# A change to a kernel

A Trainium2 kernel in raw Bass. Each change is traced through the code before it is run; then its result is given, and at the end why.

## The inputs

From the reference program:

~~~python
D_MODEL = 1024
BATCH = 1
SEQ = 256
DEPTH = 2
EPS = 1e-6
GRID_W = 64
D_MIX = D_MODEL
HEAD_DIM = 64
ATT_HEADS = (D_MIX // 2) // HEAD_DIM
ATT_KV_HEADS = 2
ATT_GROUP = ATT_HEADS // ATT_KV_HEADS
ATT_WIDTH = ATT_HEADS * HEAD_DIM
KV_WIDTH = ATT_KV_HEADS * HEAD_DIM
ATT_SCALE = HEAD_DIM ** -0.5
Q_BLOCK = 128
ROPE_THETA = 10000.0
ROPE_AXIS_DIM = HEAD_DIM // 2
HGRN_WIDTH = D_MIX // 4
HGRN_DK = 64
HGRN_DV = 64
HGRN_HEADS = HGRN_WIDTH // HGRN_DV
HGRN_CHUNK = 16
CONV_WIDTH = D_MIX - ATT_WIDTH - HGRN_WIDTH
CONV_KERNEL = 31
CONV_PAD = (CONV_KERNEL - 1) // 2
D_FF = 4 * D_MODEL
IN_COLS = ATT_WIDTH + 2 * KV_WIDTH + 5 * HGRN_WIDTH + 2 * CONV_WIDTH
N_A_LAYERS = DEPTH // 2
N_B_LAYERS = DEPTH - N_A_LAYERS
DN_ALPHA = (2.0 * DEPTH) ** 0.25
DN_BETA = (8.0 * DEPTH) ** -0.25
LN_EPS = 1e-5
HEAD_NORM_EPS = 1e-6
MIX_WIDTH = D_MODEL
MEM_LEN = 256
MEM_HEADS = 4
MEM_HEAD_DIM = D_MODEL // 16
MEM_WIDTH = MEM_HEADS * MEM_HEAD_DIM
GLA_HEADS = 4
GLA_GATE_RANK = 16
def setup_inputs(seed=0):
    out = dict(first_inputs(seed))
    for name, value in second_inputs(seed + 1).items():
        if name != "x":
            out[name + "_2"] = value
    return out
def setup_inputs(seed=0):
    import zlib
    import numpy as np
    out = dict(_drawn_inputs(seed))
    spreads = {}
    factors = {'q_norm': 5.952,
     'k_norm': 6.797,
     'conv_ln_b': 4.442,
     'a_b_gate_2': 8.0,
     'a_norm_g_2': 21.918}
    for name, (base, spread) in spreads.items():
        noise = np.random.default_rng([zlib.crc32(name.encode()), seed]).standard_normal(out[name].shape)
        drawn = base * np.exp(spread * noise) if base else spread * noise
        out[name] = jnp.asarray(drawn.astype(out[name].dtype))
    for name, factor in factors.items():
        out[name] = (out[name] * factor).astype(out[name].dtype)
    return out
~~~

## The kernel

This version passes the check below. Parts that the changes do not touch are left out, as marked.

~~~python
from contextlib import ExitStack
import numpy as np
import concourse.bass as bass
from concourse import mybir
F32 = mybir.dt.float32
BF16 = mybir.dt.bfloat16
F32R = mybir.dt.float32r
I32 = mybir.dt.int32
U32 = mybir.dt.uint32
ALU = mybir.AluOpType
ACT = mybir.ActivationFunctionType
AX = mybir.AxisListType
P = 128
LOW = 128
TOK = 256
TT = TOK // P
D = 1024
KT = D // P
DEPTH = 2
HP = 2048
SLOTS = 4
HEAD = 64
EPS = 1e-6
LN_EPS = 1e-5
HEADS = 4
LEVELS = 7
# ... lines 27 to 36 stand in the diff
MEM_H = 4
SLOT_H = 6
GROUPS = 3
DN_ALPHA = (2.0 * DEPTH) ** 0.25
# ... lines 41 to 62 left out
N_IN, N_OUT, N_UP, N_DOWN = 10, 4, 16, 16
N_FIRST = [N_IN + N_OUT + 1 + N_UP + N_DOWN + (1 if l == 0 else 0) for l in range(DEPTH)]
# ... lines 65 to 67 left out
HP_FIRST = [0, N_FIRST[0]]
HP_SHARED = sum(N_FIRST) + N_SECOND[0]
HP_SECOND = [sum(N_FIRST), HP_SHARED + N_SHARED]
HP_DENSE = [HP_SECOND[l] + N_MIX2[l] + N_OUT2[l] + N_WQ for l in range(DEPTH)]
# ... lines 72 to 97 left out
    def mark(self, ins, s=None, n=1):
        s = self.own if s is None else s
        self.count[s.name] = self.count.get(s.name, 0) + n
        ins.then_inc(s, n)
        return self.count[s.name]
    def step(self, ins, s=None):
        s = self.own if s is None else s
        self.eng.wait_ge(s, self.mark(ins, s))
def build(nc, stream, x_in, mem_in, const_in, par_in, lb_in, par2_in, wg2_in, mask_in, lev_in, rows_in, sk_in, diag_in, out):
    ctx = ExitStack()
    with ctx:
        sems = {}
        def sem(name):
            if name not in sems:
                sems[name] = ctx.enter_context(nc.semaphore(name))
            return sems[name]
        cursor = [(nc.sbuf_base + 63) // 64 * 64]
        end = nc.sbuf_usable_end // 64 * 64
        def at(name, shape, dt=F32, off=None):
            size = int(np.prod(shape[1:])) * (2 if dt == BF16 else 4)
            o = cursor[0] if off is None else off
            if off is None:
                cursor[0] += (size + 63) // 64 * 64
            assert o + size <= end, (name, o + size, end)
            return nc.alloc_sbuf_tensor_at(name, list(shape), dt, offset=o)
        RAW = at("raw", [P, SLOTS, HP])
        HI = [at(f"hi{i}", [P, HP], F32R) for i in range(SLOTS)]
        LO = [at(f"lo{i}", [P, HP + LOW // 2], F32R) for i in range(SLOTS)]
        cursor[0] += 192
        XH = at("xh", [P, KT, TOK], F32R)
        XL = at("xl", [P, KT, TOK], F32R)
# ... lines 129 to 131 left out
        SMALL = at("small", [P, 112])
# ... lines 133 to 136 left out
        LB = at("lb", [P, DEPTH, 2, 2, 2], off=end - 64 - 704 - 64)
# ... lines 138 to 140 left out
        MIXF = at("mixf", [P, KT, TOK], off=mix0)
        KS = at("ks", [P, 2, 2 * TOK])
        QS = at("qs", [P, 2, 2 * TOK])
        Q = at("q", [P, 2 * TOK])
        VR = at("vr", [P, TT, 256])
        GT = at("gt", [P, 2 * TOK])
        AC = at("ac", [P, 2 * TOK])
        EG = at("eg", [P, 2 * TOK])
        UP = at("up", [P, 2, TOK + 2 * CONV_PAD])
        W = at("w", [P, 2 * TOK])
        XX = at("xx", [P, 2, 2 * TOK])
# ... lines 152 to 161 stand in the diff
        QK2 = at("qk2", [P, 5, TOK])
        QK3 = at("qk3", [P, 5, TOK])
        LEV = at("lev", [P, LEVELS, 2, 64], off=top - 4 * LEVELS * 128)
        assert cursor[0] <= top - 4 * LEVELS * 128, (cursor[0], top)
        XS = at("xs", [P, TT, D], off=r1)
        PM = at("pm", [P, 3, 2, TOK], off=r1)
        PT = at("pt", [P, 2, 2, TOK], off=r1 + 6144)
# ... lines 169 to 178 left out
        def in_line(i):
            for l in range(DEPTH):
                h0, s0, d0 = HP_FIRST[l], HP_SECOND[l], HP_DENSE[l]
# ... lines 182 to 189 left out
        def low_part(i):
            c = 0 if in_line(i) else LOW // 4
            return LO[i % SLOTS][:, c:c + HP]
        def cst(name):
            a, b = CONST[name]
            return CST[:, a:b]
        def par(l, name, i=0, n=1):
            c = PAR[name][0] + i
            return PR[:, l, c:c + n]
        def flat(t):
            return t.rearrange("p a b -> p (a b)")
        def halves(t, m):
            return t.rearrange("p (b s m) -> p b s m", s=2, m=m)
        cursor[0] = mix0
# ... lines 204 to 209 left out
        both = cursor[0]
# ... lines 211 to 235 left out
        cursor[0] = both
# ... lines 237 to 247 left out
        cursor[0] = topk0
# ... lines 249 to 260 left out
        cursor[0] = cd0 + 16384
# ... lines 262 to 280 left out
        cursor[0] = x0 + AHEAD * slot
# ... lines 282 to 286 left out
        cursor[0] = hot0
        OB = [at(f"ob{i}", [P, UNIT, KEYS]) for i in range(HOT)]
        OA = [at(f"oa{i}", [P, UNIT, KEYS]) for i in range(HOT)]
        assert cursor[0] <= end
        tab = [nc.dram_tensor(f"gate_table{l}", [STORES, KEYS, KEYS * STORE], F32).ap() for l in range(DEPTH)]
# ... lines 292 to 298 stand in the diff
        bank_free = [sem(f"bank_free{i}") for i in range(4)]
        hi_ready, lo_ready, hp_used = sem("hi_ready"), sem("lo_ready"), sem("hp_used")
        read_out = [True] * N_HP
        for l in range(DEPTH):
            for i in range(N_DOWN - 4):
                read_out[HP_FIRST[l] + N_IN + N_OUT + 1 + N_UP + i] = False
            for i in range(N_DENSE):
                read_out[HP_DENSE[l] + i] = False
        def reads_before(i):
# ... lines 308 to 315 stand in the diff
            sp.dma_start(X[:], x_in.rearrange("(t p) d -> p t d", p=P)).then_inc(sem("x_loaded"), 16)
            for i in range(SLOTS):
                if i == 1:
                    sp.wait_ge(sem("x_loaded"), 16)
                sp.dma_start(RAW[:, i, :], stream[i]).then_inc(raw_loaded[i], 16)
            rounds = N_HP // SLOTS
            with sp.Fori(1, rounds) as g:
                for i in range(SLOTS):
                    sp.wait_ge(lo_ready, g * SLOTS + (i + 1 - SLOTS))
                    sp.dma_start(RAW[:, i, :], stream[g * SLOTS + i]).then_inc(raw_loaded[i], 16)
            for i in range(SLOTS * rounds, N_HP):
                sp.wait_ge(lo_ready, i + 1 - SLOTS)
                sp.dma_start(RAW[:, i % SLOTS, :], stream[i]).then_inc(raw_loaded[i % SLOTS], 16)
# ... lines 329 to 335 stand in the diff
                act.wait_ge(sem("nb_ready"), g + 1)
                if n >= 3:
                    act.wait_ge(sem("pt_done"), g - 2)
                for qt in range(2):
# ... lines 340 to 366 stand in the diff
                act.wait_ge(sem("pt_done"), g + 1)
                a.mark(act.activation(flat(PT[:, g % 2, :, :]), M[2][:], ACT.Copy), sem("pt_ready"))
                panel(n + 1)
                act.wait_ge(sem("pv_done"), g + 1)
                o = part(n)
                a.mark(act.activation(dst(n), M[3][o:o + 64, 0:256], ACT.Copy), sem("o_ready"))
            for n in range(heads):
# ... lines 374 to 376 left out
                    act.wait_ge(sem("pt_done"), g - 1)
                c = 16 + 8 * (g % 2)
                for qt in range(2):
                    ins = act.activation(PM[:, g % 2, qt, :], M[g % 2][:, 256 * qt:256 * qt + 256], ACT.Exp,
                                         scale=scale, bias=SMALL[:, c + 2 + qt:c + 3 + qt], accum_out=SMALL[:, c + 4 + qt:c + 5 + qt])
                a.mark(ins, sem("exp_ready"))
# ... lines 383 to 388 left out
            act.wait_ge(sem("o_ready"), g0 + heads)
        @block.scalar
        def _(act):
            a = Steps(act, sem("act_step"))
            nxt = [0]
# ... lines 394 to 411 left out
            def rstd(out_, in_, n, eps, signal=None):
                a.step(act.activation(out_, in_, ACT.Ln, scale=1.0 / n, bias=eps))
                a.step(act.activation(out_, out_, ACT.Exp, scale=-0.5), signal)
            def sigmoid(t, signal):
                a.step(act.activation(t, t, ACT.Ln, bias=1.0))
                a.mark(act.activation(t, t, ACT.Exp, scale=-1.0), signal)
# ... lines 418 to 434 left out
            for l in range(DEPTH):
                h0 = HP_FIRST[l]
# ... lines 437 to 443 left out
                else:
                    hi_to(h0 + 3)
                    act.wait_ge(hp_used, h0)
                xh_evict(2 * l, lambda k: par(l, "norm_mix", k))
                if l == 0:
# ... lines 449 to 460 stand in the diff
                    rstd(flat(QK3[:])[:, 512 * j:512 * j + n], M[2][:, 0:n], HEAD, EPS, sem("qrs_ready"))
                for u in range(N_IN):
# ... lines 463 to 473 stand in the diff
                        if l > 0:
                            act.wait_ge(sem("kvm_stored"), 32)
                        act.activation(QK[:, 4, :], b[:, 0:256], ACT.Copy)
# ... lines 477 to 484 left out
                    if u in (2, 3, 8):
                        evicted(act, i)
                        sigmoid(EG[:] if u == 8 else E[:, u - 2, :], sem("gates_ready"))
                    if u == 7:
                        qk_rstd(0)
                        qk_rstd(1)
                    if u == 8:
# ... lines 492 to 519 stand in the diff
                        a.mark(act.activation(flat(MEMH[:, 2 * kp:2 * kp + 2, :]), M[kp][:], ACT.Copy), sem("memh_ready"))
                h1 = h0 + N_IN + N_OUT + 1
# ... lines 522 to 540 left out
            for l in range(DEPTH):
# ... lines 542 to 611 left out
                            act.wait_ge(sem("pt_done"), g - 1)
# ... lines 613 to 615 left out
                        a.mark(ins, sem("exp_ready"))
                    def turned(n):
                        act.wait_ge(sem("pt_done"), 16 + n + 1)
                        a.mark(act.activation(flat(PT2[:, n % 2, :, :]), M[2][:], ACT.Copy), sem("pt_ready"))
                    def head_out(n):
                        act.wait_ge(sem("pv_done"), 16 + n + 1)
                        o = 64 * (n % 2)
                        a.mark(act.activation(MIX2[o:o + 64, 6 + n // 2, :], M[3][o:o + 64, 0:256], ACT.Copy), sem("o_ready"))
# ... lines 624 to 664 left out
                            act.wait_ge(sem("o_ready"), 16 + MEM_H)
# ... lines 666 to 792 left out
                        act.dma_start(ROWS[:], rows_in[2 * l + 1].partition_broadcast(P)).then_inc(sem("x_back"), 16)
                nxt[0] = d0 + N_DENSE
# ... lines 795 to 801 stand in the diff
                dve.wait_ge(sem("sc_done"), 8 * l + n + 1)
                v.step(dve.tensor_reduce(SMALL[:, c:c + 2], SB[n % 3][:].rearrange("p (q k) -> p q k", q=2), AX.X, ALU.max))
                v.step(dve.tensor_scalar(SMALL[:, c + 2:c + 4], SMALL[:, c:c + 2], -scale, None, ALU.mult), sem("nb_ready"))
            def head_scale(n):
                c = 16 + 8 * (n % 4)
                dve.wait_ge(sem("exp_ready"), 8 * l + n + 1)
                v.step(dve.reciprocal(SMALL[:, c + 6:c + 8], SMALL[:, c + 4:c + 6]))
                for qt in range(2):
                    ins = dve.tensor_scalar(PM[:, n % 3, qt, :], PM[:, n % 3, qt, :], SMALL[:, c + 6 + qt:c + 7 + qt], None, ALU.mult)
                v.step(ins, sem("sm_ready"))
            head_max(0)
# ... lines 813 to 824 stand in the diff
                c = 16 + 8 * (g % 2)
                dve.wait_ge(sem("sc_done"), g + 1)
                v.step(dve.tensor_reduce(SMALL[:, c:c + 2], M[g % 2][:].rearrange("p (q k) -> p q k", q=2), AX.X, ALU.max))
                v.step(dve.tensor_scalar(SMALL[:, c + 2:c + 4], SMALL[:, c:c + 2], -scale, None, ALU.mult), sem("nb_ready"))
            def head_scale(n):
                g = g0 + n
                c = 16 + 8 * (g % 2)
                dve.wait_ge(sem("exp_ready"), g + 1)
                v.step(dve.reciprocal(SMALL[:, c + 6:c + 8], SMALL[:, c + 4:c + 6]))
                for qt in range(2):
                    ins = dve.tensor_scalar(PM[:, g % 2, qt, :], PM[:, g % 2, qt, :], SMALL[:, c + 6 + qt:c + 7 + qt], None, ALU.mult)
                v.step(ins, sem("sm_ready"))
# ... lines 837 to 843 left out
        def _(dve):
            v = Steps(dve, sem("dve_step"))
            nxt = [0]
# ... lines 847 to 849 left out
            def lo_to(n):
                while nxt[0] < min(n, N_HP):
                    lo(nxt[0])
                    nxt[0] += 1
# ... lines 854 to 895 left out
            for l in range(DEPTH):
# ... lines 897 to 963 left out
                                         EG[:].rearrange("p (a t) -> p a t", a=2), ALU.mult), sem("up_ready"))
# ... lines 965 to 976 left out
                v.step(dve.tensor_tensor(flat(QK[:]), flat(QK[:]), flat(QK3[:]), ALU.add), sem("qk_ready"))
                dve.wait_ge(sem("hval_done"), 2 * STEPS * (l + 1))
                v.step(dve.tensor_copy(ACC[:], M[3][:]))
                v.mark(dve.tensor_tensor(XX[:, 0, :], ACC[:], ACC[:], ALU.mult), sem("hsq_ready"))
# ... lines 981 to 1028 stand in the diff
                        m = slice(2 * kp, 2 * kp + 2)
                        v.mark(dve.tensor_tensor(flat(MEML[:, m, :]), M[kp][:], flat(MEMH[:, m, :].bitcast(F32)), ALU.subtract), sem("meml_ready"))
                residual(h0 + N_IN)
# ... lines 1032 to 1082 left out
            for l in range(DEPTH):
# ... lines 1084 to 1124 left out
                    def head_max(n):
                        c = 16 + 8 * (n % 2)
                        dve.wait_ge(sem("sc_done"), 16 + n + 1)
                        v.step(dve.tensor_reduce(SMALL[:, c:c + 2], M[n % 2][:].rearrange("p (q k) -> p q k", q=2), AX.X, ALU.max))
                        v.step(dve.tensor_scalar(SMALL[:, c + 2:c + 4], SMALL[:, c:c + 2], -HEAD ** -0.5, None, ALU.mult), sem("nb_ready"))
                    def head_scale(n):
                        c = 16 + 8 * (n % 2)
                        dve.wait_ge(sem("exp_ready"), 16 + n + 1)
                        v.step(dve.reciprocal(SMALL[:, c + 6:c + 8], SMALL[:, c + 4:c + 6]))
                        for qt in range(2):
                            ins = dve.tensor_scalar(PM2[:, n % 2, qt, :], PM2[:, n % 2, qt, :], SMALL[:, c + 6 + qt:c + 7 + qt], None, ALU.mult)
                        v.step(ins, sem("sm_ready"))
# ... lines 1137 to 1166 left out
                def mix_low(a, b, n):
                    dve.wait_ge(sem(f"mix_high{l}"), n)
                    v.mark(dve.tensor_tensor(flat(XL[:, a:b, :]), flat(MIX2[:, a:b, :]), flat(XH[:, a:b, :].bitcast(F32)), ALU.subtract), sem(f"mix_low{l}"))
# ... lines 1170 to 1313 left out
                def lo_part(i, c):
                    part = slice(HP // 2 * c, HP // 2 * c + HP // 2)
# ... lines 1316 to 1356 left out
            v.step(dve.memset(SMALL[:, 45:46], 0.0), sem("x_final"))
        @block.gpsimd
# ... lines 1359 to 1379 stand in the diff
            pool.dma_start(memt_scr[1], turned[1]).then_inc(sem("memt_stored"), 16)
            pool.wait_ge(sem("memt_stored"), 32)
            for g in range(1, N_MEM):
# ... lines 1383 to 1390 stand in the diff
                    pool.dma_start(turned[j], memt_scr[j]).then_inc(sem("memt_loaded"), 16)
            for l in range(DEPTH):
                d0 = HP_DENSE[l]
                w0, s00 = d0 - N_WQ, PAIRS * l
                pool.wait_ge(lo_ready, w0 + 3)
                for i in range(w0 + 3, d0 + POOL_LO):
                    pool.wait_ge(hi_ready, i + 1)
                    pool.tensor_tensor(low_part(i), RAW[:, i % SLOTS, :], HI[i % SLOTS][:].bitcast(F32), ALU.subtract).then_inc(lo_ready, 1)
# ... lines 1399 to 1406 left out
        def _(pe):
# ... lines 1408 to 1472 left out
                def scores(n):
                    g = g0 + n
                    if n >= 2:
                        pe.wait_ge(sem("exp_ready"), g - 1)
                    for qt in range(2):
                        ins = pe.matmul(M[g % 2][:, 256 * qt:256 * qt + 256], q(n)[:, P * qt:P * qt + P], k(n), start=True, stop=True)
                    ins.then_inc(sem("sc_done"), 1)
# ... lines 1480 to 1486 left out
                        pe.wait_ge(sem("pt_ready"), g)
# ... lines 1488 to 1490 left out
                    ins.then_inc(sem("pt_done"), 1)
# ... lines 1492 to 1494 left out
                    pe.wait_ge(sem("pt_ready"), g + 1)
                    if n >= 1:
                        pe.wait_ge(sem("o_ready"), g)
# ... lines 1498 to 1500 left out
                    ins.then_inc(sem("pv_done"), 1)
# ... lines 1502 to 1505 left out
            for l in range(DEPTH):
# ... lines 1507 to 1510 left out
                def products(st):
# ... lines 1512 to 1517 left out
                    for d in range(2):
                        for ht in range(2):
                            for tt in range(TT):
                                for j in range(2):
# ... lines 1522 to 1527 left out
                                    elif tt == 0:
                                        key, query = c + P * d, c + P * (d if st == 0 else 1 - d)
                                        kt, qt = (ACC[o, key:key + P], Q[o, query:query + P]) if st == 0 else                                             (KS[o, d, key:key + P], QS[o, d, query:query + P])
# ... lines 1531 to 1556 left out
                def recurrence(st):
# ... lines 1558 to 1562 left out
                    if 5 <= st < 8:
                        j = st - 5
                        pe.wait_ge(sem("qsq_ready"), l + 1)
                        if j > 0:
                            pe.wait_ge(sem("qrs_ready"), 3 * l + j)
# ... lines 1568 to 1588 stand in the diff
                evicted(pe, h0)
                evicted(pe, h0 + 1)
                products(0)
# ... lines 1592 to 1599 left out
                for u in range(5, N_IN):
                    half(h0 + u, "cc", between=lambda c: within(u, c))
                for u in range(N_IN - 4, N_IN):
# ... lines 1603 to 1615 stand in the diff
                    if n >= 2:
                        pe.wait_ge(sem("pt_ready"), g - 1)
                    for kt in range(2):
# ... lines 1619 to 1652 stand in the diff
                        pe.wait_ge(sem("mixl_ready"), 2 * l + 2)
                        if l == 0:
                            pe.wait_ge(sem("memr_loaded"), 16)
                            for kp in range(4):
                                for j in range(2):
                                    for tt in range(TT):
# ... lines 1659 to 1665 stand in the diff
                with pe.Fori(0, N_UP // 4) as it:
                    for u in range(4):
# ... lines 1668 to 1732 left out
                    def scores(n):
                        if n >= 2:
                            pe.wait_ge(sem("exp_ready"), 16 + n - 1)
                        o = slice(64 * (n % 2), 64 * (n % 2) + 64)
                        for qt in range(2):
                            ins = pe.matmul(M[n % 2][:, 256 * qt:256 * qt + 256], QM[o, n // 2, P * qt:P * qt + P], KVL[o, 256 * (n // 2):256 * (n // 2) + 256],
                                            start=True, stop=True)
                        ins.then_inc(sem("sc_done"), 1)
                    def turn(n):
                        pe.wait_ge(sem("sm_ready"), 16 + n + 1)
                        if n >= 1:
                            pe.wait_ge(sem("pt_ready"), 16 + n)
                        for kt in range(2):
                            for qt in range(2):
                                ins = pe.transpose(M[2][:, 256 * kt + P * qt:256 * kt + P * qt + P], PM2[:, n % 2, qt, P * kt:P * kt + P], cst("ident"))
                        ins.then_inc(sem("pt_done"), 1)
                    def values(n):
                        pe.wait_ge(sem("pt_ready"), 16 + n + 1)
                        if n >= 1:
                            pe.wait_ge(sem("o_ready"), 16 + n)
# ... lines 1753 to 1756 left out
                        ins.then_inc(sem("pv_done"), 1)
# ... lines 1758 to 1787 left out
                            pe.wait_ge(sem("pt_ready"), 16 + MEM_H)
# ... lines 1789 to 1802 left out
                    pe.wait_ge(sem("o_ready"), 16 + MEM_H * (l + 1))
# ... lines 1804 to 1952 left out
def _wide_panels(w, order):
    k = w.shape[0] // 512
    return np.concatenate([w.reshape(k, 4, P, 2, 512)[a].transpose(2, 1, 0, 3) for a in order], 0).reshape(2 * k, P, HP)
# ... lines 1956 to 1980 left out
def _order_in():
    sizes = [512, 128, 128, 256, 256, 256, 256, 256, 256, 256]
    at = np.concatenate([[0], np.cumsum(sizes)])
    qa, ka, va, qh, ih, ff, fb, gh, ac, gc = [np.arange(at[n], at[n + 1]) for n in range(10)]
    heads = qa.reshape(8, HEAD)
    q = np.concatenate([heads[[c, c + 4]].reshape(-1) for c in range(4)])
# ... lines 1987 to 1993 stand in the diff
    f = lambda n: np.asarray(inp[n])
    parts = []
    wm = np.concatenate([_half_panels(w) for w in f("w_mem_kv_2")], 0)
# ... lines 1997 to 2003 stand in the diff
        if l == 0:
            parts.append(wm[1:2])
    par = np.concatenate([
        _columns(f("norm_mix")), _columns(f("norm_mlp")),
# ... lines 2008 to 2024 stand in the diff
    qk = np.arange(GLA_H * GLA_K).reshape(GLA_H, GLA_K)
# ... lines 2026 to 2052 left out
    rows = np.stack([np.stack([f(f"ln_{n}_g_2")[l], f(f"ln_{n}_b_2")[l]]) for l in range(DEPTH) for n in ("mix", "ffn")])
# ... lines 2054 to 2067 left out
    parts, par, lb = layout_first(inputs)
    more, par2, wg2, rows, keys = layout_second(inputs)
# ... lines 2070 to 2080 left out
~~~

## The check

Each version is built for the chip and then run in the instruction-level simulator with its race detector on. The run must end, and the outputs must be finite and agree with the reference within bounds. A version can fail by a data race, a semaphore race, a deadlock, NaN or inf, wrong values, a read of memory that it has not written, or a refusal by the build. The simulator fills memory that was never written with NaN and refuses most reads of bytes that still belong to an earlier tile. The race detector takes semaphore waits and drains, with what follows from them, as order. Queue order serves between TensorE's matmuls and transposes, except in the row-tile case below; on another engine it does not order a compute instruction's write after an earlier compute instruction's read, whatever the distance. It also counts as data races, when nothing orders them, two engines on one PSUM bank and 32-partition quadrant, reads included; two matmuls from different row tiles of one tiling mode into one bank and quadrant; and two Pool instructions in which different Q7 cores both read or both write the same 16 partitions, the cores being counted from each operand's start partition. A wait on an engine's compute instruction covers its earlier compute instructions. Most reads of SBUF or PSUM bytes last written under another tensor's name are refused, padding included.

## Change 1, to the kernel above

~~~diff
--- before.py
+++ after.py
@@ -27,10 +27,7 @@
 STEPS = LEVELS + 2
 CONV_K = 31
 DIAGS = 18
-DIAGS_LATER = 22
-PE_TAPS = DIAGS + DIAGS_LATER
-POOL_TAPS = 2 * CONV_K - PE_TAPS
-TAPS_AT = [6, 7, 7, 7, 7, 6]
+TAPS_AT = [6, 4, 3, 4, 4, 4, 6]
 CONV_PAD = 15
 D_FF = 4096
 GLA_H, GLA_K, GLA_V, GLA_C = 4, 96, 192, 64
@@ -152,10 +149,10 @@
         TB = at("tb", [P, 2 * TOK])
         ACC = at("acc", [P, 2 * TOK])
         SCN = at("scn", [P, 2 * TOK])
-        DG2 = at("dg2", [P, DIAGS_LATER, P], off=cursor[0])
+        DG2 = at("dg2", [P, CONV_K - DIAGS, 2, 64], off=cursor[0])
         TOT = [at("tot0", [P, 2, TOK]), at("tot1", [P, 2, TOK // 2])]
         SS = at("ss", [P, 2, 2, 512])
-        DG = at("dg", [P, DIAGS, P])
+        DG = at("dg", [P, DIAGS, 2, 64])
         QK = at("qk", [P, 5, TOK])
         VA = at("va", [P, TT, P])
         r1 = cursor[0]
@@ -292,7 +289,7 @@
         x_scr = nc.dram_tensor("x_scratch", [P, TT, D], F32).ap()
         PS = [ctx.enter_context(nc.psum_tensor(f"lin{i}", [P, 512], F32)) for i in range(4)]
         M = [ctx.enter_context(nc.psum_tensor(f"m{i}", [P, 512], F32)) for i in range(4)]
-        SB, TB2, OB2 = [M[0], M[1], PS[0]], [PS[2], PS[3]], [M[2], M[3]]
+        SB, TB2, OB2, CV = [M[0], M[1], PS[0]], [PS[2], PS[3]], M[3], [PS[1], M[2]]
         mem_scr = nc.dram_tensor("mem_kv_scratch", [DEPTH, P, 1024], F32).ap()
         memt_scr = nc.dram_tensor("mem_turned_scratch", [2, P, KT * TOK], F32R).ap()
         raw_loaded = [sem(f"raw_loaded{i}") for i in range(SLOTS)]
@@ -308,8 +305,6 @@
             return sum(read_out[j] for j in range(i % 4, i, 4))
         def evicted(eng, i, it=0):
             eng.wait_ge(bank_free[i % 4], reads_before(i) + 1 + it)
-        def tap_product(i):
-            return (EG, AC)[i % 4 // 2][:, 256 * (i % 2):256 * (i % 2) + 256]
         block = ctx.enter_context(nc.Block())
         @block.sync
         def _(sp):
@@ -329,7 +324,7 @@
             sp.wait_ge(sem("x_final"), 1)
             sp.dma_start(out.rearrange("(t p) d -> p t d", p=P), X[:]).then_inc(sem("out_stored"), 16)
             sp.wait_ge(sem("out_stored"), 16)
-        def eight_heads_act(act, a, l, extra, between):
+        def eight_heads_act(act, a, l, gates):
             def exps(n):
                 g = 8 * l + n
                 c = 16 + 8 * (n % 4)
@@ -340,27 +335,28 @@
                     ins = act.activation(PM[:, n % 3, qt, :], SB[n % 3][:, 256 * qt:256 * qt + 256], ACT.Exp, scale=HEAD ** -0.5,
                                          bias=SMALL[:, c + 2 + qt:c + 3 + qt], accum_out=SMALL[:, c + 4 + qt:c + 5 + qt])
                 a.mark(ins, sem("exp_ready"))
-            def out_(n):
-                act.wait_ge(sem("pv_done"), 8 * l + n + 1)
-                o = 64 * (n // 4)
-                a.mark(act.activation(MIXF[o:o + 64, n % 4, :], OB2[n % 2][o:o + 64, 0:256], ACT.Copy), sem("o_ready"))
+            def turned(n):
+                act.wait_ge(sem("pt_done"), 8 * l + n + 1)
+                if n >= 2:
+                    act.wait_ge(sem("pv_done"), 8 * l + 2 * (n // 2))
+                a.mark(act.activation(flat(PT[:, n % 2, :, :]), TB2[n % 2][:], ACT.Copy), sem("pt_ready"))
+            def out_(p):
+                act.wait_ge(sem("pv_done"), 8 * l + 2 * p + 2)
+                a.mark(act.activation(MIXF[:, p, :], OB2[:, 256 * (p % 2):256 * (p % 2) + 256], ACT.Copy), sem("o_ready"), 2)
             exps(0)
             exps(1)
-            extra(-1)
-            for n in range(8):
-                g = 8 * l + n
-                act.wait_ge(sem("pt_done"), g + 1)
-                if n >= 2:
-                    act.wait_ge(sem("pv_done"), g - 1)
-                a.mark(act.activation(flat(PT[:, n % 2, :, :]), TB2[n % 2][:], ACT.Copy), sem("pt_ready"))
-                if n + 2 < 8:
-                    exps(n + 2)
-                extra(n)
-                if n >= 1:
-                    out_(n - 1)
-                between(n)
-            out_(7)
-            act.wait_ge(sem("o_ready"), 8 * l + 8)
+            gates()
+            exps(2)
+            for p in range(4):
+                turned(2 * p)
+                if p < 3:
+                    exps(2 * p + 3)
+                turned(2 * p + 1)
+                if p < 2:
+                    exps(2 * p + 4)
+                if p >= 1:
+                    out_(p - 1)
+            out_(3)
         def attention_act(act, a, g0, heads, scale, dst, part, PM=PM, PT=PT, between=lambda n: None, panel=lambda n: None):
             def tail(n):
                 g = g0 + n
@@ -449,12 +445,6 @@
                     hi_to(h0 + 3)
                 else:
                     mem_evict(1)
-                def products(n0, n1):
-                    act.wait_ge(sem("up_ready"), l + 1)
-                    for i in range(n0, n1):
-                        if i >= 4:
-                            act.wait_ge(sem("tap_added"), POOL_TAPS * l + i - 3)
-                        a.mark(act.activation(tap_product(i), UP[:, 1, i:i + TOK], ACT.Copy, scale=par(l, "cw", CONV_K + i)), sem("tap_made"))
                 def qk_rstd(j):
                     n = 512 if j < 2 else 256
                     act.wait_ge(sem("qss_done"), 3 * l + j + 1)
@@ -463,11 +453,10 @@
                     hi_to(h0 + u + 4)
                     i = h0 + u
                     if u == 1:
-                        act.dma_start(flat(DG[:]), diag_in[l][:, 0:P * DIAGS]).then_inc(sem("diag_loaded"), 16)
+                        act.dma_start(DG[:].rearrange("p i c m -> p (i c m)"), diag_in[l][:, 0:P * DIAGS]).then_inc(sem("diag_loaded"), 16)
                     if u == 9:
-                        products(0, 4)
                         act.wait_ge(sem("hval_done"), 2 * STEPS * (l + 1))
-                        act.dma_start(flat(DG2[:]), diag_in[l][:, P * DIAGS:P * PE_TAPS]).then_inc(sem("more_diags_loaded"), 16)
+                        act.dma_start(DG2[:].rearrange("p i c m -> p (i c m)"), diag_in[l][:, P * DIAGS:P * CONV_K]).then_inc(sem("more_diags_loaded"), 16)
                     act.wait_ge(hp_used, i + 1)
                     b = PS[i % 4]
                     if u == 4:
@@ -492,28 +481,21 @@
                         qk_rstd(2)
                 evicted(act, h0 + 9)
                 hi_to(h0 + N_IN + N_OUT)
-                products(4, 6)
-                def more_products(n):
-                    if n < 0:
-                        a.step(act.activation(SCN[:], GT[:], ACT.Exp, scale=-1.0))
-                        sigmoid(SCN[:], sem("scn_ready"))
-                        act.wait_ge(sem("hss_done"), l + 1)
-                        rstd(TB[:], M[3][:], HEAD, EPS, sem("hrs_ready"))
-                    elif n < 2:
-                        products(6 + 8 * n, 14 + 8 * n)
-                def conv_silu(n):
-                    if n == 4:
-                        act.wait_ge(sem("cvar_done"), l + 1)
-                        rstd(XX[:, 1, 0:256], PS[1][:, 256:512], 256, EPS, sem("crs_ready"))
-                    elif n == 5:
-                        act.wait_ge(sem("cy_ready"), l + 1)
-                        a.step(act.activation(EG[:], AC[:], ACT.Exp, scale=-1.0))
-                        sigmoid(EG[:], sem("ceg_ready"))
-                    elif n == 6:
-                        act.wait_ge(sem("mix_ready"), l + 1)
-                        a.mark(act.activation(flat(XH[:, 4:8, :]), flat(MIXF[:, 4:8, :]), ACT.Copy), sem("mixh_ready"))
-                eight_heads_act(act, a, l, more_products, conv_silu)
-                a.step(act.activation(flat(XH[:, 0:4, :]), flat(MIXF[:, 0:4, :]), ACT.Copy), sem("mixh_ready"))
+                def gates():
+                    a.step(act.activation(SCN[:], GT[:], ACT.Exp, scale=-1.0))
+                    sigmoid(SCN[:], sem("scn_ready"))
+                    act.wait_ge(sem("hss_done"), l + 1)
+                    rstd(TB[:], M[3][:], HEAD, EPS, sem("hrs_ready"))
+                eight_heads_act(act, a, l, gates)
+                act.wait_ge(sem("o_ready"), 8 * l + 8)
+                a.mark(act.activation(flat(XH[:, 0:4, :]), flat(MIXF[:, 0:4, :]), ACT.Copy), sem("mixh_ready"))
+                act.wait_ge(sem("cvar_done"), l + 1)
+                rstd(XX[:, 1, 0:256], M[1][:, 0:256], 256, EPS, sem("crs_ready"))
+                act.wait_ge(sem("cy_ready"), l + 1)
+                a.step(act.activation(EG[:], AC[:], ACT.Exp, scale=-1.0))
+                sigmoid(EG[:], sem("ceg_ready"))
+                act.wait_ge(sem("mix_ready"), l + 1)
+                a.mark(act.activation(flat(XH[:, 4:8, :]), flat(MIXF[:, 4:8, :]), ACT.Copy), sem("mixh_ready"))
                 if l == 0:
                     for kp in range(4):
                         act.wait_ge(sem("mt_done"), kp + 1)
@@ -795,7 +777,7 @@
                 hi_to(d0 + N_DENSE + 2)
                 act.wait_ge(sem("ln_var"), 2 * l + 2)
                 rstd(SMALL[:, 60:62], SMALL[:, 56:60].rearrange("p (t k) -> p t k", k=2)[:, :, 1], 1, LN_EPS, sem("ln_rstd"))
-        def eight_heads_dve(dve, v, l, between):
+        def eight_heads_dve(dve, v, l, recurrent):
             scale = HEAD ** -0.5
             def head_max(n):
                 c = 16 + 8 * (n % 4)
@@ -813,12 +795,13 @@
             head_max(1)
             head_scale(0)
             head_max(2)
-            for n in range(8):
-                if n + 1 < 8:
-                    head_scale(n + 1)
-                between(n)
-                if n + 3 < 8:
-                    head_max(n + 3)
+            head_scale(1)
+            head_max(3)
+            recurrent()
+            for n in range(2, 8):
+                head_scale(n)
+                if n + 2 < 8:
+                    head_max(n + 2)
         def attention_dve(dve, v, g0, heads, scale, PM=PM, between=lambda n: None):
             def head_max(n):
                 g = g0 + n
@@ -981,48 +964,44 @@
                 def mix_low(a, b, n):
                     dve.wait_ge(sem("mixh_ready"), n)
                     v.step(dve.tensor_tensor(flat(XL[:, a:b, :]), flat(MIXF[:, a:b, :]), flat(XH[:, a:b, :].bitcast(F32)), ALU.subtract), sem("mixl_ready"))
-                def other_outputs(n):
-                    if n in (0, 4):
-                        lo_to(h0 + N_IN + N_OUT - (n == 0))
-                    if n == 1:
-                        dve.wait_ge(sem("hrs_ready"), l + 1)
-                        v.step(dve.tensor_tensor(SCN[:], SCN[:], GT[:], ALU.mult))
-                        for ht in range(2):
-                            c = slice(256 * ht, 256 * ht + 256)
-                            v.step(dve.scalar_tensor_tensor(out=ACC[:, c], in0=ACC[:, c], scalar=par(l, "ng", ht), in1=TB[:, c],
-                                                            op0=ALU.mult, op1=ALU.mult))
-                        v.step(dve.tensor_tensor(flat(MIXF[:, 4:6, :]), ACC[:], SCN[:], ALU.mult))
-                    elif n == 2:
-                        dve.wait_ge(sem("taps_done"), l + 1)
-                        dve.wait_ge(sem("tap_added"), POOL_TAPS * (l + 1))
-                        v.step(dve.tensor_scalar(AC[:, 0:256], PS[1][:, 0:256], par(l, "cb", 0), None, ALU.add), sem("cy0_ready"))
-                        v.step(dve.scalar_tensor_tensor(out=AC[:, 256:512], in0=PS[1][:, 256:512], scalar=par(l, "cb", 1), in1=W[:, 256:512],
-                                                        op0=ALU.add, op1=ALU.add), sem("cy0_ready"))
-                    elif n == 3:
-                        dve.wait_ge(sem("csum_done"), l + 1)
-                        for ct in range(2):
-                            c = slice(256 * ct, 256 * ct + 256)
-                            v.step(dve.scalar_tensor_tensor(out=W[:, c], in0=PS[1][:, 0:256], scalar=-1.0 / 256, in1=AC[:, c], op0=ALU.mult, op1=ALU.add))
-                            v.step(dve.tensor_tensor(EG[:, c], W[:, c], W[:, c], ALU.mult), sem("csq_ready"))
-                    elif n == 5:
-                        dve.wait_ge(sem("crs_ready"), l + 1)
-                        for ct in range(2):
-                            c = slice(256 * ct, 256 * ct + 256)
-                            v.step(dve.scalar_tensor_tensor(out=W[:, c], in0=W[:, c], scalar=par(l, "lng", ct), in1=XX[:, 1, 0:256],
-                                                            op0=ALU.mult, op1=ALU.mult))
-                            ins = dve.tensor_scalar(AC[:, c], W[:, c], par(l, "lnb", ct), None, ALU.add)
-                            if ct == 0:
-                                v.step(ins)
-                            else:
-                                v.step(ins, sem("cy_ready"))
-                    elif n == 6:
-                        dve.wait_ge(sem("ceg_ready"), l + 1)
-                        v.step(dve.tensor_tensor(flat(MIXF[:, 6:8, :]), AC[:], EG[:], ALU.mult), sem("mix_ready"))
-                    elif n == 7:
-                        mix_low(4, 8, 2 * l + 1)
+                def recurrent_output():
+                    dve.wait_ge(sem("hrs_ready"), l + 1)
+                    v.step(dve.tensor_tensor(SCN[:], SCN[:], GT[:], ALU.mult))
+                    for ht in range(2):
+                        c = slice(256 * ht, 256 * ht + 256)
+                        v.step(dve.scalar_tensor_tensor(out=ACC[:, c], in0=ACC[:, c], scalar=par(l, "ng", ht), in1=TB[:, c],
+                                                        op0=ALU.mult, op1=ALU.mult))
+                    v.step(dve.tensor_tensor(flat(MIXF[:, 4:6, :]), ACC[:], SCN[:], ALU.mult))
                 lo_to(h0 + N_IN + N_OUT - 2)
-                eight_heads_dve(dve, v, l, other_outputs)
-                mix_low(0, 4, 2 * l + 2)
+                eight_heads_dve(dve, v, l, recurrent_output)
+                mix_low(0, 4, 2 * l + 1)
+                dve.wait_ge(sem("taps_done"), 2 * (l + 1))
+                for ct in range(2):
+                    for r in range(2):
+                        o = 64 * (r if ct == 0 else 1 - r)
+                        ins = dve.tensor_scalar(AC[o:o + 64, 256 * ct:256 * ct + 256], CV[r][o:o + 64, 0:256], par(l, "cb", ct)[o:o + 64], None, ALU.add)
+                        v.mark(ins, sem("cy0_ready"))
+                dve.wait_ge(sem("cy0_ready"), 4 * (l + 1))
+                dve.wait_ge(sem("csum_done"), l + 1)
+                for ct in range(2):
+                    c = slice(256 * ct, 256 * ct + 256)
+                    v.step(dve.scalar_tensor_tensor(out=W[:, c], in0=M[0][:, 0:256], scalar=-1.0 / 256, in1=AC[:, c], op0=ALU.mult, op1=ALU.add))
+                    v.step(dve.tensor_tensor(EG[:, c], W[:, c], W[:, c], ALU.mult), sem("csq_ready"))
+                dve.wait_ge(sem("crs_ready"), l + 1)
+                for ct in range(2):
+                    c = slice(256 * ct, 256 * ct + 256)
+                    v.step(dve.scalar_tensor_tensor(out=W[:, c], in0=W[:, c], scalar=par(l, "lng", ct), in1=XX[:, 1, 0:256],
+                                                    op0=ALU.mult, op1=ALU.mult))
+                    ins = dve.tensor_scalar(AC[:, c], W[:, c], par(l, "lnb", ct), None, ALU.add)
+                    if ct == 0:
+                        v.step(ins)
+                    else:
+                        v.step(ins, sem("cy_ready"))
+                dve.wait_ge(sem("ceg_ready"), l + 1)
+                v.step(dve.tensor_tensor(flat(MIXF[:, 6:8, :]), AC[:], EG[:], ALU.mult), sem("mix_ready"))
+                mix_low(4, 8, 2 * l + 2)
+                dve.wait_ge(lo_ready, h0 + N_IN + N_OUT)
+                nxt[0] = h0 + N_IN + N_OUT
                 if l == 0:
                     for kp in range(4):
                         dve.wait_ge(sem("memh_ready"), kp + 1)
@@ -1359,21 +1338,15 @@
         def _(pool):
             pool.wait_ge(sem("x_loaded"), 16)
             pool.dma_start(LEV[:], lev_in).then_inc(sem("lev_loaded"), 16)
-            def add_products(l):
-                sums = W[:, 256:512]
-                for i in range(POOL_TAPS):
-                    n = POOL_TAPS * l + i
-                    pool.wait_ge(sem("tap_made"), n + 1)
-                    if i == 0:
-                        ins = pool.tensor_copy(sums, tap_product(i))
-                    else:
-                        pool.wait_ge(sem("tap_added"), n)
-                        ins = pool.tensor_tensor(sums, sums, tap_product(i), ALU.add)
-                    ins.then_inc(sem("tap_added"), 1)
+            def out_low(l):
+                for i in range(HP_FIRST[l] + N_IN + 2, HP_FIRST[l] + N_IN + N_OUT):
+                    pool.wait_ge(hi_ready, i + 1)
+                    pool.wait_ge(lo_ready, i)
+                    pool.tensor_tensor(low_part(i), RAW[:, i % SLOTS, :], HI[i % SLOTS][:].bitcast(F32), ALU.subtract).then_inc(lo_ready, 1)
             pool.wait_ge(sem("hval_done"), 2 * STEPS)
             pool.dma_start(MEMR[:], mem_in.rearrange("(t p) d -> p t d", p=P)).then_inc(sem("memr_loaded"), 16)
             turned = [t[:].rearrange("p k t -> p (k t)") for t in (MEMH, MEML)]
-            add_products(0)
+            out_low(0)
             pool.wait_ge(sem("memh_ready"), 4)
             pool.dma_start(memt_scr[0], turned[0]).then_inc(sem("memt_stored"), 16)
             pool.wait_ge(sem("meml_ready"), 4)
@@ -1383,8 +1356,8 @@
                 if g == 1:
                     pool.wait_ge(hp_used, HP_MEM[1] - 4)
                 elif g == 2:
-                    add_products(1)
-                    pool.wait_ge(sem("mixl_ready"), 3)
+                    out_low(1)
+                    pool.wait_ge(sem("mixl_ready"), 4)
                 else:
                     pool.wait_ge(sem("gon_ready"), 4)
                 for j in range(2):
@@ -1568,21 +1541,24 @@
                         over_heads(j, "blk", "qss_done")
                 done = [0]
                 def taps(k):
-                    for n in range(done[0], done[0] + TAPS_AT[k]):
-                        if n == 0:
+                    for i in range(done[0], done[0] + TAPS_AT[k]):
+                        if i == 0:
                             pe.wait_ge(sem("diag_loaded"), 16 * (l + 1))
-                        if n == DIAGS:
+                        if i == DIAGS:
                             pe.wait_ge(sem("more_diags_loaded"), 16 * (l + 1))
-                        ct, i = (0, n) if n < CONV_K else (1, n - CONV_K + POOL_TAPS)
-                        ins = pe.matmul(PS[1][:, 256 * ct:256 * ct + 256], DG[:, n, :] if n < DIAGS else DG2[:, n - DIAGS, :], UP[:, ct, i:i + TOK],
-                                        start=(n == 0), stop=(i == CONV_K - 1), skip_group_check=True)
-                    if n == PE_TAPS - 1:
-                        ins.then_inc(sem("taps_done"), 1)
+                        for ct in range(2):
+                            for r in range(2):
+                                p, o = slice(64 * r, 64 * r + 64), 64 * (r if ct == 0 else 1 - r)
+                                taps_i = DG[p, i, ct, :] if i < DIAGS else DG2[p, i - DIAGS, ct, :]
+                                ins = pe.matmul(CV[r][o:o + 64, 0:256], taps_i, UP[p, ct, i:i + TOK], start=(i == 0), stop=(i == CONV_K - 1),
+                                                skip_group_check=True)
+                                if i == CONV_K - 1 and ct == 1:
+                                    ins.then_inc(sem("taps_done"), 1)
                     done[0] += TAPS_AT[k]
-                def over_channels(ready, src, c0, done):
-                    pe.wait_ge(sem(ready), 2 * (l + 1))
+                def over_channels(ready, src, bank, done):
+                    pe.wait_ge(sem(ready[0]), ready[1] * (l + 1))
                     for ct in range(2):
-                        ins = pe.matmul(PS[1][:, c0:c0 + 256], cst("ones"), src[:, 256 * ct:256 * ct + 256], start=(ct == 0), stop=(ct == 1))
+                        ins = pe.matmul(bank[:, 0:256], cst("ones"), src[:, 256 * ct:256 * ct + 256], start=(ct == 0), stop=(ct == 1))
                     ins.then_inc(sem(done), 1)
                 for u in range(5):
                     half(h0 + u, "rr" if u == 0 else "cr" if u == 4 else "cc", inst=2 * l if u == 0 else None)
@@ -1603,13 +1579,16 @@
                     evicted(pe, h0 + u)
                 pe.wait_ge(sem("up_ready"), l + 1)
                 pe.wait_ge(sem("qk_ready"), l + 1)
-                def scores(n):
-                    part, g = slice(64 * (n // 4), 64 * (n // 4) + 64), 8 * l + n
-                    if n >= 3:
-                        pe.wait_ge(sem("exp_ready"), g - 2)
+                def scores(p):
+                    if p >= 1:
+                        pe.wait_ge(sem("exp_ready"), 8 * l + 2 * p - 1)
                     for qt in range(2):
-                        ins = pe.matmul(SB[n % 3][:, 256 * qt:256 * qt + 256], QK[part, n % 4, P * qt:P * qt + P], QK[part, 4, :], start=True, stop=True)
-                    ins.then_inc(sem("sc_done"), 1)
+                        for r in range(2):
+                            rows = slice(64 * r, 64 * r + 64)
+                            ins = pe.matmul(SB[(2 * p + r) % 3][:, 256 * qt:256 * qt + 256], QK[rows, p, P * qt:P * qt + P], QK[rows, 4, :],
+                                            start=True, stop=True)
+                            if qt == 1:
+                                ins.then_inc(sem("sc_done"), 1)
                 def turn(n):
                     g = 8 * l + n
                     pe.wait_ge(sem("sm_ready"), g + 1)
@@ -1619,34 +1598,33 @@
                         for qt in range(2):
                             ins = pe.transpose(TB2[n % 2][:, 256 * kt + P * qt:256 * kt + P * qt + P], PM[:, n % 3, qt, P * kt:P * kt + P], cst("ident"))
                     ins.then_inc(sem("pt_done"), 1)
-                for n in range(3):
-                    scores(n)
+                def pair_values(p):
+                    pe.wait_ge(sem("pt_ready"), 8 * l + 2 * p + 2)
+                    if p >= 2:
+                        pe.wait_ge(sem("o_ready"), 8 * l + 2 * p - 2)
+                    elif p == 0:
+                        pe.wait_ge(sem("hrs_ready"), l + 1)
+                    for kt in range(2):
+                        for r in range(2):
+                            o = slice(64 * r, 64 * r + 64)
+                            ins = pe.matmul(OB2[o, 256 * (p % 2):256 * (p % 2) + 256], VA[:, kt, o], PT[:, r, kt, :], start=(kt == 0), stop=(kt == 1),
+                                            skip_group_check=True)
+                            if kt == 1:
+                                ins.then_inc(sem("pv_done"), 1)
+                scores(0)
                 pe.wait_ge(sem("hsq_ready"), l + 1)
                 pe.matmul(M[3][:], cst("blk"), XX[:, 0, :], start=True, stop=True).then_inc(sem("hss_done"), 1)
                 taps(0)
-                turn(0)
-                for n in range(8):
-                    g, o = 8 * l + n, 64 * (n // 4)
-                    if n + 1 < 8:
-                        turn(n + 1)
-                    if n < 3:
-                        taps(1 + 2 * n)
-                    if n + 3 < 8:
-                        scores(n + 3)
-                    if n < 2:
-                        taps(2 + 2 * n)
-                    elif n == 2:
-                        over_channels("cy0_ready", AC, 0, "csum_done")
-                    elif n == 3:
-                        over_channels("csq_ready", EG, 256, "cvar_done")
-                    pe.wait_ge(sem("pt_ready"), g + 1)
-                    if n >= 2:
-                        pe.wait_ge(sem("o_ready"), g - 1)
-                    elif n == 1:
-                        pe.wait_ge(sem("hrs_ready"), l + 1)
-                    for kt in range(2):
-                        ins = pe.matmul(OB2[n % 2][o:o + 64, 0:256], VA[:, kt, o:o + 64], PT[:, n % 2, kt, :], start=(kt == 0), stop=(kt == 1))
-                    ins.then_inc(sem("pv_done"), 1)
+                scores(1)
+                taps(1)
+                for p in range(4):
+                    turn(2 * p)
+                    turn(2 * p + 1)
+                    if p + 2 < 4:
+                        scores(p + 2)
+                    taps(2 + p)
+                    pair_values(p)
+                taps(6)
                 pe.wait_ge(sem("mixl_ready"), 2 * l + 1)
                 for u in range(N_OUT):
                     if u == 2:
@@ -1659,7 +1637,11 @@
                                         k = 2 * kp + j
                                         ins = pe.transpose(M[kp][:, 256 * j + P * tt:256 * j + P * tt + P], MEMR[:, tt, P * k:P * k + P], cst("ident"))
                                 ins.then_inc(sem("mt_done"), 1)
-                    wide(h0 + N_IN + u, h0 + N_IN, u % 2, XH, XL, 4 - 4 * (u // 2), u < 2, u >= 2)
+                    wide(h0 + N_IN + u, h0 + N_IN, u % 2, XH, XL, 4 * (u // 2), u < 2, u >= 2)
+                    if u == 0:
+                        over_channels(("cy0_ready", 4), AC, M[0], "csum_done")
+                    elif u == 1:
+                        over_channels(("csq_ready", 2), EG, M[1], "cvar_done")
                 h1 = h0 + N_IN + N_OUT + 1
                 mem_panel(2 * l)
                 transposes(1 + 2 * l, XS2, lambda: pe.wait_ge(sem("rows_ready"), 2 * l + 2), 2)
@@ -1987,7 +1969,9 @@
     return np.concatenate([ih, qh, ff, fb, ka, va, q, ac, gc, gh])
 def _order_out():
     heads = np.arange(512).reshape(8, HEAD)
-    return np.concatenate([heads[[c, c + 4]].reshape(-1) for c in range(4)] + [np.arange(512, 1024)])
+    return np.concatenate([heads[[c, c + 4]].reshape(-1) for c in range(4)] + [np.arange(512, 896), np.arange(960, 1024), np.arange(896, 960)])
+def _swapped(v):
+    return v[:, np.concatenate([np.arange(128), np.arange(192, 256), np.arange(128, 192)])]
 def _columns(v):
     return v.reshape(v.shape[0], -1, P).transpose(0, 2, 1)
 def layout_first(inp):
@@ -1997,7 +1981,7 @@
     oi, oo = _order_in(), _order_out()
     for l in range(DEPTH):
         parts.append(_half_panels(f("w_in")[l][:, oi]))
-        parts.append(_wide_panels(f("w_out")[l][oo], (1, 0)))
+        parts.append(_wide_panels(f("w_out")[l][oo], (0, 1)))
         parts.append(wm[2 * l:2 * l + 1])
         parts.append(_half_panels(f("w_mlp_in")[l]))
         parts.append(_wide_panels(f("w_mlp_out")[l], range(8)))
@@ -2008,17 +1992,17 @@
         np.tile(f("q_norm"), (1, 2))[:, :, None], np.tile(f("k_norm"), (1, 2))[:, :, None],
         _columns(f("hgrn_norm")),
         f("conv_w").reshape(DEPTH, CONV_K, 2, P).transpose(0, 3, 2, 1).reshape(DEPTH, P, 62),
-        _columns(f("conv_b")), _columns(f("conv_ln_g")), _columns(f("conv_ln_b"))], axis=2)
+        _columns(_swapped(f("conv_b"))), _columns(_swapped(f("conv_ln_g"))), _columns(_swapped(f("conv_ln_b")))], axis=2)
     lb = np.stack([f("hgrn_lb_fwd"), f("hgrn_lb_bwd")], 1).reshape(DEPTH, 2, 2, P).transpose(3, 0, 1, 2).reshape(P, 8)
     lb = np.concatenate([lb, np.zeros((P, 8), np.float32)], 1)
     return parts, par, lb
 def _tap_matrices(w):
-    d = np.zeros((DEPTH, P, PE_TAPS, P), np.float32)
+    d = np.zeros((DEPTH, P, CONV_K, 2, 64), np.float32)
     p = np.arange(P)
-    for n in range(PE_TAPS):
-        ct, i = (0, n) if n < CONV_K else (1, n - CONV_K + POOL_TAPS)
-        d[:, p, n, p] = w[:, i, P * ct:P * ct + P]
-    return d.reshape(DEPTH, P, PE_TAPS * P)
+    for i in range(CONV_K):
+        for ct in range(2):
+            d[:, p, i, ct, p % 64] = w[:, i, P * ct:P * ct + P]
+    return d.reshape(DEPTH, P, CONV_K * P)
 def layout_second(inp):
     f = lambda n: np.asarray(inp[n])
     parts = []
~~~

### Trace

1. The diff, hunk by hunk.
 - Constants: `TAPS_AT` now has seven entries; the Pool taps go.
 - `DG`/`DG2` become `[P, i, 2, 64]`; DG2 holds 13 taps.
 - PSUM names: `OB2` becomes the single bank `M[3]`, and `CV = [PS[1], M[2]]`.
 - `eight_heads_act`: `turned(n)`, and `out_(p)` per pair, with `o_ready` raised by 2.
 - ACT: tap products go, DMA views change, conv sigmoid moves after the heads.
 - DVE: heads run straight through with `recurrent` in the middle; conv steps follow; mix_low order is swapped.
 - Pool: `out_low` replaces `add_products`; a `mixl_ready` wait goes from 3 to 4.
 - PE: taps as 64-row tiles, `over_channels` into M[0]/M[1], paired `scores` and `pair_values`, wide order.
 - Host: w_out rows, swapped conv parameters, new tap matrices.

2. Taps count. 6+4+3+4+4+4+6 = 31 = `CONV_K`. The calls are `taps(0)`, `taps(1)`, `taps(2 + p)` for p = 0..3, and `taps(6)`, which is seven. At i = 30, ct = 1, r = 0 and r = 1 each raise `taps_done`, so 2 per layer, and DVE waits for `2 * (l + 1)`. The counts match.

3. Space and shapes. DG holds 18·128·4 = 9216 bytes, as before. DG2 holds 13·128·4 = 6656 bytes against 22·128·4 = 11264 before. Both shrink or stay equal. The DMA covers columns `P * DIAGS` to `P * CONV_K`, 13·128 elements, equal to DG2's row.

4. Do taps put two row tiles in one bank? r = 0 writes only CV[0] = PS[1] and r = 1 only CV[1] = M[2]. Inside CV[0], ct = 0 lands on partitions 0-63 and ct = 1 on 64-127; in CV[1] it is reversed. The `start` at i = 0 clears per bank and quadrant written, as the Trainium skill's PSUM page states, so the two groups in a bank lie in different quadrants and keep their sums. For channel tile 1 the output is swapped by 64 partitions. `_swapped` exchanges the last two 64-blocks of the parameters and `_order_out` exchanges 896-959 with 960-1023. The layout is consistent.

5. The cy0 step: `AC[o:o + 64, ...]`, `CV[r][o:o + 64, 0:256]` and `par(...)[o:o + 64]` all start at partition o, one PSUM input. Legal for DVE, and every AC column and partition is written across the four trips.

6. Scores by pair. Pair 0 writes M[0] and M[1]; pair 1 writes PS[0] and M[0]; pair 2 M[1] and PS[0]; pair 3 M[0] and M[1]. The two row tiles of a pair take different banks. The pair-p wait is `exp_ready >= 8l + 2p - 1`: p = 1 needs exps(0), the last reader of M[0]; p = 2 needs exps(2), covering exps(1) and exps(2), readers of M[1] and PS[0]; p = 3 needs exps(4), covering heads 3 and 4. Each bank reuse is ordered, and `head_max` reads come before the matching exps through `nb_ready`.

7. Can the new head order deadlock? ACT runs exps 0, 1, gates, exps 2, turned(0), exps 3, turned(1), exps 4. gates needs `hss_done`, which PE issues after scores(0). exps(2) needs head 2's max, after scores(1), which needs exps(0). exps(4) needs scores(2), after turn(1) and exps(2). In the middle trip, turn(2) needs `sm_ready` 3 and scores(3) needs exps(4). ACT's exps(6) needs scores(3), which PE issues before pair_values(1), so no loop. In the last trips pair_values(3) needs `o_ready` 4, from out_(1) in ACT's p = 2 trip. It runs through.

8. Now M[3] in the value stage. PE: `OB2[o, 256 * (p % 2):256 * (p % 2) + 256]`; ACT: `OB2[:, 256 * (p % 2):256 * (p % 2) + 256]`. Both halves are in one 2 KiB bank, M[3], and each covers all four quadrants. Previously even and odd heads had M[2] and M[3]. Is out_(p-1)'s read ordered against pair_values(p)'s write?

9. By hand, l = 0, p = 1. PE's pair_values(1) waits `pt_ready >= 4`; the branch `if p >= 2 ... elif p == 0` gives it no further wait. ACT's p = 1 trip is turned(2), exps(5), turned(3), exps(6), out_(0). turned(3) raises `pt_ready` to 4, and only afterwards does out_(0) read `M[3][:, 0:256]`, after waiting `pv_done >= 2`, which pair_values(0) gave. So pair_values(1) may write `M[3][:, 256:512]` while out_(0) reads columns 0-255.

10. Could another PE wait close it? Before pair_values(1) PE passes turn(2), turn(3), scores(3) with `exp_ready >= 5`, and taps(3). All of these are signalled by ACT or DVE work issued before out_(0); none waits for `o_ready`. In the other direction, out_(0) needs only `pv_done` 2, not 4; the `pt_done` and `nb_ready` waits ahead of it do not come from pair_values(1). exps(6) waits on sc_done 7 (scores(3)), which PE issues before pair_values(1). Neither order exists.

11. p = 2 repeats it: pair_values(2) waits `o_ready >= 2`, that is out_(0), while out_(1) follows turned(5) and reads columns 256-511 as PE writes 0-255. p = 3 waits for `o_ready` 4, out_(1), and races out_(2). Disjoint columns do not help: the PSUM page says two engines on one bank and quadrant collide, a matmul write against a ScalarE read included, and the check counts that as a data race.

12. Pair 0 is closed by `hrs_ready`, which follows ACT's rstd read of M[3]; DVE's copy to ACC precedes `hsq_ready`. This one is sound.

13. Remaining places. `out_low` writes LO for slots 12 and 13 without an `hp_used` wait of its own; it waits `hi_ready`, whose producer's waits are left out. `over_channels` into M[0] and M[1] follows all heads. The bank choice of `wide` is left out, so whether its u = 0 touches PS[1] beside the cy0 reads cannot be settled here.

14. Weighing. Build operands, counts and deadlock order look sound, so the run should reach layer 0's attention. There PE's write of one half of M[3] and ACT's read of the other are unordered at p = 1, with a plain window since turned(3) frees PE one exps before out_(0). The forecast is a data race on that PSUM bank.

Verdict before the run: it fails with a data race (chance of passing: 4 in 100).

### Result

The version failed with a data race.

~~~text
PsumBankConflict: PSUM bank conflict (core 0): Activation READ(m3) and the earlier PE WRITE(m3) both use PSUM bank 7, partitions 0-31, and nothing orders them: the earlier instruction is PE instruction #901 and engine Activation is only synchronized with PE instructions through #881.
Prior Instruction I-8965 :  PE Matmult out=[dt.float32@m3_set+256:[[512, 64], [1, 256]]] in=[dt.float32@pt_94_set+256:[[1024, 128], [1, 256]], dt.float32@va_88_set+128:[[256, 128], [1, 64]]] start_tensor_calc=False stop_tensor_calc=True tile_size=(128, 64) tile_position=(0, 0)  update:S[pv_done]++1
Current Instruction I-410 : ACT Activation out=[dt.float32@mixf_68_set:[[2048, 128], [1, 256]]] in=[dt.float32@m3_set:[[512, 128], [1, 256]], 0, 1, 0] func=ActivationFunctionType.Copy  update:S[o_ready]+=2
~~~

## Trying a fix

Steps 8 to 11 found this. The ACT READ(m3) at column 0 is `out_(0)`; the earlier PE WRITE(m3) at offset 256 is the second value matmul of `pair_values(1)`. Bank 7 is shared, so each pair after the first must wait for `o_ready` of the pair just before it.

~~~diff
--- before.py
+++ after.py
@@ -1601,7 +1601,7 @@
                 def pair_values(p):
                     pe.wait_ge(sem("pt_ready"), 8 * l + 2 * p + 2)
-                    if p >= 2:
-                        pe.wait_ge(sem("o_ready"), 8 * l + 2 * p - 2)
-                    elif p == 0:
+                    if p >= 1:
+                        pe.wait_ge(sem("o_ready"), 8 * l + 2 * p)
+                    else:
                         pe.wait_ge(sem("hrs_ready"), l + 1)
                     for kt in range(2):
~~~

The new wait puts every `out_(p - 1)` read before the next write of M[3]. The risk is a deadlock: `out_(0)` stands behind exps(6), which needs scores(3), and PE issues that before `pair_values(1)`; `out_(1)` and `out_(2)` need turns up to 5 and 7, also issued earlier. No loop appears. The untested conv tail, the Pool's `out_low` and the left-out `wide` remain as lesser risks. Chance of passing: 85 in 100.

The patched version passed the check.

The run confirms that the `o_ready` wait of `8 * l + 2 * p` orders the accesses without a deadlock; the patched version was not run on a chip. It cures the fault and gives up the overlap of `pair_values(p)` with `out_(p - 1)`. The "second value matmul" is the third issued, with kt = 1, r = 0. "must wait" is too strong: `out_(p - 1)` ahead of the awaited `pt_ready` also orders them. The check asked for no other mending.

## Why change 1 failed

The deciding rule is stated by both the check and the Trainium skill's PSUM page: two engines may not use one bank and quadrant at once, even at disjoint columns.

Before the change, `OB2[n % 2]` alternated over M[2] and M[3], and PE's `o_ready` wait of `g - 1` covered `out_(n - 2)`, the last read of the same bank. On a chip an overlap raises `PSUM_COLLISION` and can corrupt the read, so harm is possible.

The trace in hindsight. The forecast was right, by the right cause. Step 9 and the conclusion of step 10 decided it.

Step 10 is false in "exps(6) waits on sc_done 7": `exps` waits for `nb_ready`, 7 here; `sc_done` 7 is DVE's wait in `head_max(6)`. The step's conclusion still follows, since `scores(3)` comes before `pair_values(1)` on PE.

Step 13 is false in "slots 12 and 13": those are panels in layer 0; with `i % SLOTS` the slots are 0 and 1. Its doubts on `hp_used` and on the bank of `wide` rested on left-out lines; the patched version passed with that code unchanged, so the check raised no objection to them.

To carry over. When a change merges two alternating PSUM output banks into halves of one bank, check that, in each quadrant that both touch, every write of one half is ordered before or after every read of the other half by another engine, counting the semaphore for each trip, the second included.
